# A change to a kernel

A Trainium2 kernel in raw Bass. Each change is traced through the code before it is run; then its result is given, and at the end why.

## The inputs

From the reference program:

~~~python
D_MODEL = 2048
BATCH = 1
SEQ = 512
DEPTH = 1
DEC_BATCH = 8
DEC_SEQ = 8
PAST_LEN = 512
PAGE_SIZE = 128
N_HEADS = 8
HEAD_DIM = 128
D_ATT = N_HEADS * HEAD_DIM
N_KV_HEADS = 2
GROUP = N_HEADS // N_KV_HEADS
IDX_HEADS = 16
IDX_DIM = 64
TOPK_MAX = 256
D_CONV = 1024
CONV_WIDTH = 31
N_META = 16
Q_BLOCK = 128
N_BRANCH = 2
DEEPNORM_ALPHA = (2.0 * DEPTH) ** 0.25
DEEPNORM_BETA = (8.0 * DEPTH) ** -0.25
LN_EPS = 1e-5
NEG = -1e30
IN_SPLITS = (D_ATT, N_KV_HEADS * HEAD_DIM, N_KV_HEADS * HEAD_DIM, IDX_HEADS * IDX_DIM, IDX_DIM,
             IDX_HEADS, D_ATT, 2 * D_CONV, D_CONV, N_BRANCH * D_MODEL)
D_IN = sum(IN_SPLITS)
kernel_name = 'dsa_conformer_gated_hybrid_step'
_drawn_inputs = setup_inputs
def setup_inputs(seed: int = 0) -> dict:
    key = jax.random.key(seed)
    ks = jax.random.split(key, 24)
    n_pages = PAST_LEN // PAGE_SIZE
    n_used = DEC_BATCH * n_pages
    n_phys = (n_used * 5 + 3) // 4
    f32 = jnp.float32
    nrm = lambda k, s: jax.random.normal(k, s, f32)
    page_table = jax.random.permutation(ks[6], n_phys)[:n_used].reshape(DEC_BATCH, n_pages).astype(jnp.int32)
    return {
        'x_prompt': nrm(ks[0], (BATCH, SEQ, D_MODEL)),
        'x_sample': nrm(ks[1], (DEC_BATCH, DEC_SEQ, D_MODEL)),
        'cache_k': nrm(ks[2], (n_phys, PAGE_SIZE, N_KV_HEADS, HEAD_DIM)),
        'cache_v': nrm(ks[3], (n_phys, PAGE_SIZE, N_KV_HEADS, HEAD_DIM)),
        'cache_idx_k': nrm(ks[4], (n_phys, PAGE_SIZE, IDX_DIM)),
        'state_conv': 0.5 * nrm(ks[5], (DEC_BATCH, CONV_WIDTH - 1, D_CONV)),
        'page_table': page_table,
        'meta_tokens': nrm(ks[7], (N_META, D_MODEL)),
        'w_in': nrm(ks[8], (D_MODEL, D_IN)) * D_MODEL ** -0.5,
        'ln_idx_g': 1.0 + 0.05 * nrm(ks[9], (IDX_DIM,)),
        'ln_idx_b': 0.02 * nrm(ks[10], (IDX_DIM,)),
        'w_dw': nrm(ks[11], (CONV_WIDTH, D_CONV)) * CONV_WIDTH ** -0.5,
        'b_dw': 0.02 * nrm(ks[12], (D_CONV,)),
        'ln_conv_g': 1.0 + 0.05 * nrm(ks[13], (D_CONV,)),
        'ln_conv_b': 0.02 * nrm(ks[14], (D_CONV,)),
        'w_att_out': nrm(ks[15], (D_ATT, D_MODEL)) * (D_ATT ** -0.5 * DEEPNORM_BETA),
        'w_conv_out': nrm(ks[16], (D_CONV, D_MODEL)) * (D_CONV ** -0.5 * DEEPNORM_BETA),
        'w_o': nrm(ks[17], (D_MODEL, D_MODEL)) * (D_MODEL ** -0.5 * DEEPNORM_BETA),
        'ln_post_g': 1.0 + 0.05 * nrm(ks[18], (D_MODEL,)),
        'ln_post_b': 0.02 * nrm(ks[19], (D_MODEL,)),
    }
def setup_inputs(seed=0):
    import zlib
    import numpy as np
    out = dict(_drawn_inputs(seed))
    spreads = {}
    factors = {'b_dw': 8.0, 'ln_conv_g': 8.0, 'ln_conv_b': 47.727, 'ln_post_b': 2.917, 'cache_k': 2.939}
    for name, (base, spread) in spreads.items():
        noise = np.random.default_rng([zlib.crc32(name.encode()), seed]).standard_normal(out[name].shape)
        drawn = base * np.exp(spread * noise) if base else spread * noise
        out[name] = __import__('jax').numpy.asarray(drawn.astype(out[name].dtype))
    for name, factor in factors.items():
        out[name] = (out[name] * factor).astype(out[name].dtype)
    return out
~~~

## The kernel

This version passes the check below. Parts that the changes do not touch are left out, as marked.

~~~python
from contextlib import ExitStack
import concourse.bass as bass
import numpy as np
# ... lines 4 to 9 stand in the diff
AX_X = mybir.AxisListType.X
ds = bass.ds
P = 128
D = 2048
SEQ = 512
META = 16
LP = SEQ + META
DB = 8
DS = 8
PAST = 512
PAGES = PAST // P
HEADS, DH, KVH = 8, 128, 2
GROUP = HEADS // KVH
IH, IDIM = 16, 64
DC = 1024
CW = 31
TAIL = CW - 1
ALPHA = 2.0 ** 0.25
EPS = 1e-5
TOK = LP + DB * DS
HALF = TOK // 2
OUTT = slice(META, TOK)
OUTW = TOK - META
OUTH = OUTW // 2
YROWS = [P, P, P, P, OUTW - 4 * P]
IQ0 = P
IQW = TOK - IQ0
KC = D // P
# ... lines 38 to 49 left out
TOP_P = min(256, SEQ // 4)
TOP_S = min(256, LS // 4)
# ... lines 52 to 57 stand in the diff
ZA_FIRST = N_CU - N_ZA
N_END = 117
C_OF = N_IQ
GT1 = N_ZA - N_GT
# ... lines 62 to 84 left out
        at = 4 * P + r if r < LAST else PAST + r % DS
# ... lines 86 to 102 left out
LANDED = landed_after()
def build(nc, x_prompt, x_sample, cache_k, cache_v, cache_idx_k, state_conv, page_table,
# ... lines 105 to 112 left out
    def at(name, shape, dt, offset):
        return nc.alloc_sbuf_tensor_at(name, shape, dt, offset=base + offset)
# ... lines 115 to 120 stand in the diff
    w_extra = at("w_extra", [P, 2, D], F32R, (TILES + 2) * D * 4)
    W0 = 2 * XB
    BL = KC * P * 4
# ... lines 124 to 129 stand in the diff
    qT = at("qT", [P, 8, TOK], F32, B0)
    iqT = at("iqT", [P, 8, TOK], F32, B0 + HB)
    zc = at("zc", [P, 8, TOK], F32, B0 + HB)
    vpage = at("vpage", [P, 4, PAGES, 2 * DH], F32, B0 + HB)
# ... lines 134 to 141 stand in the diff
    w_last = at("w_last", [P, 2, SHALF], F32, R0 + 5760)
    kv = at("kv", [P, TILES, 2 * KVH * DH], F32, R0 + 7104)
    v_new = at("v_new", [DS, DB // 2, KVH * DH], F32, R0 + 7104)
    scores_s = at("scores_s", [P, KVH, LP], F32, R0 + 13120)
# ... lines 146 to 152 left out
    tmp_gate = at("tmp_gate", [P, 2, OUTW], F32, S0 + 7264)
# ... lines 154 to 167 left out
    U = at("U", [P, 8, UW], F32, R0)
    tmp_lin = at("tmp_lin", [P, 2, TOK], F32, R0 + 27584)
    tmp_tanh = at("tmp_tanh", [P, 2, TOK], F32, R0 + 27584 + 4736)
# ... lines 171 to 177 left out
    M0 = B0 + 2 * XB
# ... lines 179 to 189 left out
    c_acc = at("c_acc", [P, TOK], F32, M0 + 3488)
    c_sum = at("c_sum", [P, TOK], F32, M0 + 3488 + 2368)
    c_rstd = at("c_rstd", [P, TOK], F32, M0 + 3488 + 4736)
    tailT = at("tailT", [P, 8, TAIL + DB * DS], F32, M0 + 3488 + 4736)
# ... lines 194 to 199 stand in the diff
    wcol = small[:, 48:56]
    top8 = small[:, 56:64]
# ... lines 202 to 205 left out
    half_b = small[:, 80:88]
    ymv = small[:, 112:114]
# ... lines 208 to 213 stand in the diff
        def sem(name):
            return ctx.enter_context(nc.semaphore(name))
        x_here = [sem(f"x_here{i}") for i in range(10)]
# ... lines 217 to 222 stand in the diff
        dw_here = sem("dw_here")
        pages_here = sem("pages_here")
        raw_here = [sem("raw_here0"), sem("raw_here1")]
        hi_ready = sem("hi_ready")
        lo_ready = sem("lo_ready")
        block_used = sem("block_used")
        xhi_ready = sem("xhi_ready")
        slice_used = sem("slice_used")
        xlo_ready = sem("xlo_ready")
# ... lines 232 to 241 left out
        tile_taken = sem("tile_taken")
# ... lines 243 to 300 left out
        conv_summed = sem("conv_summed")
# ... lines 302 to 339 left out
        def w_cols(c0, k0=0, kn=KC, width=P, w=w_in):
# ... lines 341 to 349 left out
        HEAD_UNITS = 3 * IH
# ... lines 351 to 356 left out
        unit_bank = [(4, 5, 6, 7, 1, 3)[u % 6] for u in range(HEAD_UNITS)]
# ... lines 358 to 367 left out
        Y_BANK = 4
# ... lines 369 to 375 left out
            return [(h0 + j, before + j, j // per, (j % per) * 2 * P) for j in range(nh)]
# ... lines 377 to 382 stand in the diff
            def buffer_free(n):
                sp.wait_ge(hi_ready, n - 1)
                sp.wait_ge(lo_ready, n - 1)
            def load_rows(n, w, k0, c0):
                if n >= 2:
                    buffer_free(n)
                sp.dma_start(raw[:, n % 2, :].rearrange("p (k c) -> p k c", k=4),
                             w[k0 * P:(k0 + 4) * P, c0:c0 + 512].rearrange("(k p) c -> p k c", p=P)
                             ).then_inc(raw_here[n % 2], 16)
            def load_tile(n, c0, buf):
                buffer_free(n)
                sp.dma_start(raw[:, buf, :].rearrange("p (k c) -> p k c", k=KC),
                             w_cols(c0).rearrange("(k p) c -> p k c", p=P)).then_inc(raw_here[buf], 16)
# ... lines 396 to 527 left out
            sp.dma_start(conv_prompt[0], u_tail[0:TAIL, :]).then_inc(tail_stored, 16)
# ... lines 529 to 532 left out
            def branch_pair(i):
                for b in range(2):
                    n = N_BR + 2 * i + b
                    buffer_free(n)
                    for c, w in ((0, w_att_out), (1, w_conv_out)):
                        sp.dma_start(raw[:, n % 2, c * DC:(c + 1) * DC].rearrange("p (k c) -> p k c", k=8),
                                     w[:, (2 * i + b) * P:(2 * i + b + 1) * P].rearrange("(k p) c -> p k c", p=P)
                                     ).then_inc(raw_here[n % 2], 16)
# ... lines 541 to 548 stand in the diff
                for g, dst in ((0, gate0), (1, gate1)):
# ... lines 550 to 555 left out
            sp.wait_ge(block_used, N_WO)
# ... lines 557 to 579 left out
        def _(pool):
            steps = [0]
            def link(ins):
                steps[0] += 1
                ins.then_inc(pool_step, 1)
                pool.wait_ge(pool_step, steps[0])
            def split_lo(n, buf, width=KC * P):
                pool.wait_ge(hi_ready, n + 1)
                nc.gpsimd.tensor_tensor(wlo[:, buf, 0:width], raw[:, buf, 0:width],
                                        whi[:, buf, 0:width].bitcast(F32), ALU.subtract).then_inc(lo_ready, 1)
            for k in range(8):
# ... lines 591 to 594 left out
                else:
                    pool.wait_ge(hi_ready, n + 1)
                nc.gpsimd.tensor_tensor(wlo[:, n, c], raw[:, n, c], whi[:, n, c].bitcast(F32), ALU.subtract
# ... lines 598 to 614 stand in the diff
                t, lin, q = tmp_tanh[:, s, OUTT], tmp_lin[:, s, OUTT], qT[:, j, OUTT]
                link(nc.gpsimd.tensor_tensor(t, t, lin, ALU.mult))
                link(nc.gpsimd.tensor_tensor(t, t, lin, ALU.add))
                pool.wait_ge(s_o_taken, 2)
                nc.gpsimd.tensor_tensor(q, q, t, ALU.mult).then_inc(za_used, 1)
            def silu_zc(n, j):
                pool.wait_ge(tile_taken, n - C_OF + 3)
# ... lines 622 to 624 left out
                nc.gpsimd.tensor_tensor(lin, t, lin, ALU.add).then_inc(zc_done, 1)
            def sum_conv(k):
                pool.wait_ge(conv_done, k + 1)
                sums = c_sum[:, LP:TOK].rearrange("p (b t) -> p b t", b=DB)
                before, before_s = c_sum[:, META:LP], sums
                if k == 1:
                    before, before_s = U[:, 0, TAIL + META:EXT], sample_cols(U, 0)[:, :, TAIL:]
# ... lines 632 to 652 stand in the diff
                                    ALU.subtract).then_inc(lo_ready, 1)
            src, dst = (N_END - 1) % 2, N_END % 2
# ... lines 655 to 660 left out
        def _(act):
            def split_hi(n, buf, landed, width=KC * P, first=False):
                act.wait_ge(raw_here[buf], landed)
                if not first:
                    act.wait_ge(block_used, n - 1)
                nc.scalar.activation(whi[:, buf, 0:width], raw[:, buf, 0:width], ACT.Copy).then_inc(hi_ready, 1)
            def tile_ps(b, width=OUTH):
                return ps[:, 2 * b:2 * b + 2, 0:width]
            def pairs(a):
                return a.rearrange("p (h t) -> p h t", h=2)
# ... lines 671 to 683 stand in the diff
                if k < 8:
                    n, q = divmod(k, 4)
                    c = slice(512 * q, 512 * q + 512)
                    act.wait_ge(first_here[3 * n + q] if q < 3 else raw_here[n], 16)
                    nc.scalar.activation(whi[:, n, c], raw[:, n, c], ACT.Copy
# ... lines 689 to 711 stand in the diff
                    act.wait_ge(idx_out, u + 1)
                    if u >= 8:
                        act.wait_ge(relu_used, u - 7)
# ... lines 715 to 721 stand in the diff
            nc.scalar.activation(ikiw[0:ROWS[4], 4, :], ps[0:ROWS[4], 5, 320:400], ACT.Copy).then_inc(ikiw_ready, 1)
            next_hi(N_IQ)
# ... lines 724 to 727 left out
            for t in range(TILES):
                act.wait_ge(kv_out, t + 1)
                nc.scalar.activation(kv[0:ROWS[t], t, :], ps[0:ROWS[t], KV_BANKS[t], :], ACT.Copy).then_inc(kv_ready, 1)
# ... lines 731 to 733 left out
            nc.scalar.activation(ikT2[:, 0:512], ps[:, 7, :], ACT.Copy).then_inc(turned_taken, 1)
# ... lines 735 to 744 left out
            for q in range(8):
# ... lines 746 to 761 left out
                if q == PROD_PAIRS + 1:
                    act.wait_ge(sums_out, PRODS)
                    s4 = bias[0:SROWS, bias_at[4] + PAD:]
                    nc.scalar.activation(s4[:, 0:512], ps[0:SROWS, 6, :], ACT.Copy).then_inc(last_scored, 1)
# ... lines 766 to 777 stand in the diff
                if 1 <= s <= GROUPS:
# ... lines 779 to 781 left out
                    for k in range(4):
# ... lines 783 to 788 left out
                        nc.scalar.activation(dst, src, ACT.Copy).then_inc(pT_ready, 1)
# ... lines 790 to 815 left out
            def exps(s):
# ... lines 817 to 823 left out
                if s == S_LAST:
                    act.wait_ge(last_max, 1)
                    nc.scalar.activation(probs_last[:, :], probs_last[:, :], ACT.Exp, bias=neg_max[:, 0:1],
                                         accum_out=exp_sum[:, 0:1]).then_inc(last_exp, 1)
                if s in (S_NEW[1], S_NEW[3]):
                    half = S_NEW.index(s) // 2
                    for g in range(KVH):
                        act.wait_ge(s_max, 2 * half + g + 1)
                        nc.scalar.activation(scores_s[:, g, 0:LS], scores_s[:, g, 0:LS], ACT.Exp,
                                             bias=neg_max[:, g:g + 1], accum_out=exp_sum[:, g:g + 1]).then_inc(s_exp, 1)
            for s in range(PAIRS):
# ... lines 835 to 841 stand in the diff
                            store_biases()
                        if s == GROUPS - 1:
                            load_biases_last()
                        if s == S_LAST:
# ... lines 846 to 897 stand in the diff
                                         ps[0:TAIL + DB * DS, 6:8, :], ACT.Copy).then_inc(tail_ready, 1)
            def normed(j):
# ... lines 900 to 903 left out
                nc.scalar.activation(tmp_lin[:, b, META:LP], U[:, j, TAIL + META:EXT], ACT.Identity,
                                     scale=half_g[:, j:j + 1], bias=half_b[:, j:j + 1])
                nc.scalar.activation(tmp_lin[:, b, LP:TOK].rearrange("p (b t) -> p b t", b=DB),
                                     sample_cols(U, j)[:, :, TAIL:], ACT.Identity,
                                     scale=half_g[:, j:j + 1], bias=half_b[:, j:j + 1]).then_inc(lin_ready, 1)
                act.wait_ge(lin_ready, j + 1)
# ... lines 910 to 929 stand in the diff
                    nc.scalar.activation(c_rstd[:, OUTT], c_sum[:, OUTT], ACT.Sqrt).then_inc(std_ready, 1)
# ... lines 931 to 939 stand in the diff
                    act.wait_ge(c_ready, k - 7)
                nc.scalar.activation(xhi[:, k, OUTT], qT[:, k, OUTT] if k < 8 else zc[:, k - 8, OUTT], ACT.Copy
                                     ).then_inc(xhi_ready, 1)
            for j in range(KC):
# ... lines 944 to 947 left out
                nc.scalar.activation(mhi[:, j, :], m_tmp[:, j % 2, :], ACT.Copy).then_inc(mhi_ready, 1)
# ... lines 949 to 972 left out
        def _(dve):
            steps = [0]
            def link(ins):
                steps[0] += 1
                ins.then_inc(dve_step, 1)
                dve.wait_ge(dve_step, steps[0])
            link(nc.vector.memset(ones[:, :], 1.0 / DC))
            dve.sem_inc(ones_ready, 1)
            link(nc.vector.memset(mv, 1.0))
            for k in range(KC):
# ... lines 983 to 988 stand in the diff
                r = ROWS[t]
                link(nc.vector.bn_stats(st[0:r, 6 * t:6 * t + 6], ikiw[0:r, t, 0:IDIM]))
                link(nc.vector.bn_aggr(mv[0:r, 2 * t:2 * t + 2], st[0:r, 6 * t:6 * t + 6]))
            var = mv.rearrange("p (t c) -> p t c", c=2)[:, :, 1]
            nc.vector.tensor_scalar(var, var, EPS, None, ALU.add).then_inc(ik_var, 1)
# ... lines 994 to 1174 left out
            with dve.Fori(0, 8) as j:
                row = U[:, ds(j, 1), :].rearrange("p a w -> p (a w)")
# ... lines 1177 to 1232 left out
            for j in range(8):
                row, new = U[:, j, :], sample_cols(U, j)[:, :, TAIL:]
# ... lines 1235 to 1244 left out
            nc.vector.tensor_scalar(c_sum[:, OUTT].rearrange("p (h t) -> p h t", h=2), ps[:, 4:6, 0:OUTH], EPS, None,
                                    ALU.add).then_inc(std_in, 1)
            dve.wait_ge(std_ready, 1)
            link(nc.vector.reciprocal(c_rstd[:, OUTT], c_rstd[:, OUTT]))
            for j in range(8):
                row, new = U[:, j, :], sample_cols(U, j)[:, :, TAIL:]
                some = row[:, TAIL + META:EXT]
                link(nc.vector.tensor_tensor(some, some, c_rstd[:, META:LP], ALU.mult))
                nc.vector.tensor_tensor(new, new, c_rstd[:, LP:TOK].rearrange("p (b t) -> p b t", b=DB), ALU.mult
                                        ).then_inc(n_ready, 1)
                if j >= 1:
# ... lines 1256 to 1262 stand in the diff
            def low_mixed(j):
                dve.wait_ge(mhi_ready, j + 1)
                nc.vector.tensor_tensor(mlo[:, j, :], m_tmp[:, j % 2, 0:SEQ], mhi[:, j, 0:SEQ].bitcast(F32),
                                        ALU.subtract).then_inc(mlo_ready, 1)
                nc.vector.tensor_tensor(mboth[:, j, DB * DS:], m_tmp[:, j % 2, SEQ:], mhi[:, j, SEQ:].bitcast(F32),
                                        ALU.subtract).then_inc(mlo_ready, 1)
            for j in range(KC):
                o = 4 * ((j + 1) % 2)
                dve.wait_ge(gate_here[j // 2], 32)
                dve.wait_ge(block_used, N_BR + j + 1)
# ... lines 1273 to 1284 left out
            for n in range(4):
                for i, t in enumerate(Y_ORDER if n == 3 else range(TILES)):
# ... lines 1287 to 1301 left out
                    if n == 3:
                        row = y[0:r, t, :]
# ... lines 1304 to 1317 left out
        def _(pe):
            mm = nc.tensor.matmul
            def block_ready(n):
                pe.wait_ge(lo_ready, n + 1)
            def rows_block(n, buf, act_hi, act_lo, k0, first, last, out_sem, empty=None, ready=True,
# ... lines 1323 to 1326 left out
                for t in some:
                    r = heights[t]
                    cols = slice(t * P, t * P + r)
# ... lines 1330 to 1344 left out
                    if t == TILES - 1:
                        ins.then_inc(block_used, 1)
                    elif last:
                        ins.then_inc(out_sem, 1)
            def tile_block(buf, bank, k0=0, kn=KC, t0=META, width=OUTH, each=None):
                w = [t[:, buf, :].rearrange("p (k c) -> p k c", k=KC) for t in (whi, wlo)]
                for k in range(k0, k0 + kn):
                    for half in range((TOK - t0) // width):
                        for m, (b, x) in enumerate(((0, xhi), (0, xlo), (1, xhi))):
                            ins = mm(ps[:, bank + half, 0:width], w[b][:, k, :],
                                     x[:, k, t0 + half * width:t0 + (half + 1) * width],
                                     start=(k == k0 and m == 0), stop=(k == k0 + kn - 1 and m == 2))
# ... lines 1357 to 1369 stand in the diff
            def tiles(n0, count, **cols):
                turns = count // 4
# ... lines 1372 to 1377 left out
            pe.wait_ge(ones_ready, 1)
            for _ in range(10):
                mm(ps[:, 7, 0:P], ones[:, :], ones[:, :], start=True, stop=True)
            for n in range(4):
                w = [t[:, n % 2, :].rearrange("p (k c) -> p k c", k=4) for t in (whi, wlo)]
                for k in range(4):
# ... lines 1384 to 1397 left out
                    pe.wait_ge(xlo_ready, 4 * n + k + 1)
                    for c in range(2 * KVH):
                        for m, (b, x) in enumerate(((0, xhi), (0, xlo), (1, xhi))):
                            for half in range(2):
# ... lines 1402 to 1419 stand in the diff
                for c in range(2 * KVH):
                    src = (kT[:, c, :] if c < KVH else vT[:, c - KVH, :])[:, t * P:t * P + ROWS[t]]
                    ins = nc.tensor.transpose(ps[0:ROWS[t], KV_BANKS[t], c * DH:(c + 1) * DH], src, ident)
# ... lines 1423 to 1426 left out
            for t in range(TILES):
# ... lines 1428 to 1434 stand in the diff
            pe.wait_ge(kv_ready, TILES)
# ... lines 1436 to 1443 left out
            def idx_units(u0, u1):
                for u in range(u0, u1):
                    h, i = head_units[u]
                    n = (i + 1) * P
                    half = slice(64 * (h % 2), 64 * (h % 2) + 64)
# ... lines 1449 to 1454 stand in the diff
            pe.wait_ge(turned_taken, 2)
# ... lines 1456 to 1537 left out
            def within_pair(s):
# ... lines 1539 to 1569 left out
                if s == O_LAST:
                    pe.wait_ge(last_pT_ready, 1)
                    for g in range(KVH):
                        g0 = KVH * DH + g * DH
                        cols = slice(64 * g, 64 * g + 64)
# ... lines 1575 to 1638 left out
            tiles(N_G2 + 4, 2)
            one_tile(N_BR - 2, 0)
# ... lines 1641 to 1647 stand in the diff
                                 x[:, k, META + half * OUTH:META + (half + 1) * OUTH],
                                 start=(k % 8 == 0 and m == 0), stop=(k % 8 == 7 and m == 2))
            ins.then_inc(block_used, 1)
            def branch(n, buf, o):
                block_ready(n)
                tile_block(buf, o, 0, 8)
                tile_block(buf, o + 2, 8, 8).then_inc(block_used, 1)
            pe.wait_ge(tile_taken, N_BR - C_OF + 2)
# ... lines 1656 to 1666 left out
            for t in Y_ORDER:
                rows_block(N_END - 3, (N_END - 3) % 2, mhi, mlo, 4, False, False, y_out, ready=(t == 0), some=(t,),
                           bank=Y_BANK)
                rows_block(N_END - 2, None, mhi, mlo, 8, False, False, y_out, ready=(t == 0), some=(t,), bank=Y_BANK,
                           halves=(w_extra[:, 0, :], w_extra[:, 1, :]))
                rows_block(N_END - 1, N_END % 2, mhi, mlo, 12, False, True, y_out, ready=False, some=(t,),
                           bank=Y_BANK, quarters=(t == 0))
# ... lines 1674 to 1706 left out
~~~

## The check

Each version is built for the chip and then run in the instruction-level simulator with its race detector on. The run must end, and the outputs must be finite and agree with the reference within bounds. A version can fail by a data race, a semaphore race, a deadlock, NaN or inf, wrong values, a read of memory that it has not written, or a refusal by the build. The simulator fills memory that was never written with NaN and refuses most reads of bytes that still belong to an earlier tile. The race detector takes semaphore waits and drains, with what follows from them, as order. Queue order serves between TensorE's matmuls and transposes, except in the row-tile case below; on another engine it does not order a compute instruction's write after an earlier compute instruction's read, whatever the distance. It also counts as data races, when nothing orders them, two engines on one PSUM bank and 32-partition quadrant, reads included; two matmuls from different row tiles of one tiling mode into one bank and quadrant; and two Pool instructions in which different Q7 cores both read or both write the same 16 partitions, the cores being counted from each operand's start partition. A wait on an engine's compute instruction covers its earlier compute instructions. Most reads of SBUF or PSUM bytes last written under another tensor's name are refused, padding included.

## Change 1, to the kernel above

~~~diff
--- before.py
+++ after.py
@@ -4,6 +4,8 @@
 from concourse import mybir
 F32 = mybir.dt.float32
 F32R = mybir.dt.float32r
+F16 = mybir.dt.float16
+BF16 = mybir.dt.bfloat16
 I32 = mybir.dt.int32
 ALU = mybir.AluOpType
 ACT = mybir.ActivationFunctionType
@@ -52,6 +54,11 @@
 EXT = TAIL + LP
 UW = EXT + DB * (TAIL + DS)
 N_KV, N_IK, N_IQ, N_Q, N_GT, N_ZA, N_CU, N_Z2, N_G2, N_BR, N_WO = 0, 4, 5, 13, 21, 45, 47, 71, 77, 85, 101
+EXP_MASK = 127 << 23
+EXP_ONE = 2.0 ** 23
+MARGIN = 2
+SCALE_UP = 2.0 ** (77 - MARGIN)
+SCALE_DOWN = 2.0 ** (50 + MARGIN)
 CHUNKS = 8
 CU_STEP = 3
 N_TAIL = N_G2 - 2
@@ -115,6 +122,7 @@
     XB = KC * TOK * 4
     xhi = at("xhi", [P, KC, TOK], F32R, 0)
     xlo = at("xlo", [P, KC, TOK], F32R, XB)
+    x16 = at("x16", [P, KC, 2, TOK], F16, 0)
     y = at("y", [P, TILES, D], F32, 0)
     post_g = at("post_g", [P, D], F32, TILES * D * 4)
     post_b = at("post_b", [P, D], F32, (TILES + 1) * D * 4)
@@ -124,6 +132,10 @@
     raw = at("raw", [P, 2, KC * P], F32, W0)
     whi = at("whi", [P, 2, KC * P], F32R, W0 + 2 * BL)
     wlo = at("wlo", [P, 2, KC * P], F32R, W0 + 4 * BL)
+    whi16 = at("whi16", [P, 2, KC * P], F16, W0 + 2 * BL)
+    wlo16 = at("wlo16", [P, 2, KC * P], F16, W0 + 4 * BL)
+    squares = at("squares", [P, KC * P], BF16, W0 + 3 * BL)
+    scaled = at("scaled", [P, KC * P], F32, W0 + 5 * BL)
     B0 = W0 + 6 * BL
     HB = 8 * TOK * 4
     xn = at("xn", [P, KC, TOK], F32, B0)
@@ -134,8 +146,11 @@
     dist_c = at("dist_c", [P, 2 * LP], F32, B0 + HB)
     idx_kT = at("idx_kT", [P, DB // 2, PAST], F32, B0 + HB + 4224)
     relus = at("relus", [P, 8, 4 * P], F32, B0)
-    idx_gb = at("idx_gb", [P, 2, IDIM], F32, B0 + 17408)
     R0 = B0 + 2 * HB
+    idx_gb = at("idx_gb", [P, 2, IDIM], F32, R0 + 6272)
+    ikw = at("ikw", [P, 2, KC * 80], F32R, R0 + 7104)
+    x_squares = at("x_squares", [P, KC, TOK], BF16, R0 + 17344)
+    first_squares = at("first_squares", [P, KC * P], BF16, R0 + 17344)
     kT = at("kT", [P, KVH, TOK], F32, R0)
     ik_new = at("ik_new", [P, DB * DS], F32, R0 + 4736)
     iq_last = at("iq_last", [P, IH // 2 * LAST], F32, R0 + 5248)
@@ -194,6 +209,10 @@
     yst = at("yst", [P, TILES, 24], F32, M0 + 3488 + 4736)
     m_tmp = at("m_tmp", [P, 2, OUTW], F32, M0 + 3488)
     ident = cst[:, C_ID:C_ID + P]
+    ones16 = at("ones16", [P, P], BF16, M0 + 11680)
+    few32 = at("few32", [P, 18], F32, M0 + 11936)
+    few16 = at("few16", [P, 4], BF16, M0 + 12032)
+    fewint = at("fewint", [P, 4], I32, M0 + 12064)
     st = small[:, 0:30]
     mv = small[:, 30:40]
     rs = small[:, 40:45]
@@ -208,6 +227,12 @@
     y_rstd = small[:, 114:119]
     wait_carrier = small[:, 124:125]
     wcol_last = small[:, 125:127]
+    w_sq, w_sq16 = few32[:, 0:2], few16[:, 0:2]
+    w_norm, w_scale, w_back = few32[:, 2:4], few32[:, 4:6], few32[:, 6:8]
+    x_sq, x_sq16 = few32[:, 8:9], few16[:, 2:3]
+    x_norm, x_scale, x_back = few32[:, 9:10], few32[:, 10:11], few32[:, 11:12]
+    w_half = fewint[:, 0:1]
+    x_half, x_inverse = fewint[:, 2:3], fewint[:, 3:4]
     with ExitStack() as ctx:
         ps_t = ctx.enter_context(nc.psum_tensor("ps", [P, 8 * 512], F32))
         ps = ps_t[:, :].rearrange("p (b n) -> p b n", b=8)
@@ -217,6 +242,11 @@
         ones_ready = sem("ones_ready")
         first_here = [sem(f"first_here{i}") for i in range(6)]
         first_hi = sem("first_hi")
+        squares_step = sem("squares_step")
+        x_norm_here = sem("x_norm_here")
+        norm_here = sem("norm_here")
+        scale_step = sem("scale_step")
+        x_scale_ready = sem("x_scale_ready")
         first_lo = sem("first_lo")
         consts_here = sem("consts_here")
         consts2_here = sem("consts2_here")
@@ -377,6 +407,15 @@
         def sample_cols(a, j):
             v = a[:, j, EXT:UW] if isinstance(j, int) else a[:, ds(j, 1), EXT:UW].rearrange("p a w -> p (a w)")
             return v.rearrange("p (b w) -> p b w", b=DB)
+        def norm_slot(n):
+            return (n - N_IQ) % 2
+        def norm_col(n):
+            return ps[:, 2 * norm_slot(n), 511:512]
+        def squares_at(n):
+            return 2 * (n - N_IQ) + 4
+        HALF_AT, SCALE_AT, SCALED_AT, INVERSE_AT, BACK_AT = 1, 2, 3, 4, 5
+        def scale_at(n, step):
+            return 5 * (n - N_IQ) + step
         block = ctx.enter_context(nc.Block())
         @block.sync
         def _(sp):
@@ -541,8 +580,8 @@
             branch_pair(0)
             for s in gate_stored:
                 sp.wait_ge(s, 16 * 16)
-            sp.wait_ge(xhi_ready, 2 * KC)
-            sp.wait_ge(xlo_ready, 2 * KC)
+            sp.wait_ge(xhi_ready, 3 * KC)
+            sp.wait_ge(xlo_ready, 3 * KC)
             for i in range(8):
                 if i:
                     branch_pair(i)
@@ -598,17 +637,44 @@
                                         ).then_inc(first_lo if q < 3 else lo_ready, 1)
             for n in range(2, N_IK):
                 split_lo(n, n % 2)
-            split_lo(N_IK, 0, KC * 80)
-            with pool.Fori(0, (N_Q + 2 - N_IQ) // 2) as i:
-                for b in range(2):
-                    split_lo(N_IQ + b + i * 2, (N_IQ + b) % 2)
+            pool.wait_ge(hi_ready, N_IK + 1)
+            nc.gpsimd.tensor_tensor(ikw[:, 1, :], raw[:, 0, 0:KC * 80], ikw[:, 0, :].bitcast(F32), ALU.subtract
+                                    ).then_inc(lo_ready, 1)
+            def split_scaled(n, times):
+                slot, buf = norm_slot(n), n % 2
+                scale, back = w_scale[:, slot:slot + 1], w_back[:, slot:slot + 1]
+                pool.wait_ge(norm_here, n - N_IQ + 1)
+                nc.gpsimd.tensor_scalar(w_half, w_norm[:, slot:slot + 1].bitcast(I32), 2.0 ** -24, None, ALU.mult
+                                        ).then_inc(scale_step, 1)
+                pool.wait_ge(scale_step, scale_at(n, HALF_AT))
+                nc.gpsimd.tensor_scalar(scale.bitcast(I32), w_half, -EXP_ONE, (204 - MARGIN) * EXP_ONE, ALU.mult, ALU.add
+                                        ).then_inc(scale_step, 1)
+                pool.wait_ge(scale_step, scale_at(n, SCALE_AT))
+                pool.wait_ge(lo_ready, n)
+                if n == N_IQ:
+                    pool.wait_ge(block_used, N_IK)
+                nc.gpsimd.tensor_scalar(scaled[:, :], raw[:, buf, :], scale, None, ALU.mult).then_inc(scale_step, 1)
+                pool.wait_ge(scale_step, scale_at(n, SCALED_AT))
+                pool.wait_ge(hi_ready, n + 1)
+                nc.gpsimd.tensor_tensor(wlo16[:, buf, :], scaled[:, :], whi16[:, buf, :], ALU.subtract
+                                        ).then_inc(lo_ready, 1)
+                pool.wait_ge(tile_taken, n - C_OF + 1)
+                nc.gpsimd.tensor_scalar(back.bitcast(I32), w_half, EXP_ONE, (50 + MARGIN) * EXP_ONE, ALU.mult, ALU.add
+                                        ).then_inc(scale_step, 1)
+                pool.wait_ge(scale_step, scale_at(n, INVERSE_AT))
+                nc.gpsimd.tensor_scalar(back, back, times, x_back, ALU.mult, ALU.mult).then_inc(scale_step, 1)
+            pool.wait_ge(x_scale_ready, 1)
+            for n in range(N_IQ, N_Q):
+                split_scaled(n, 1.0)
+            for n in range(N_Q, N_Q + 2):
+                split_scaled(n, DH ** -0.5)
             pool.wait_ge(relu_used, HEAD_UNITS)
             pool.wait_ge(hi_ready, N_Q + 3)
             nc.gpsimd.memset(qT[:, :, 0:META], 0.0).then_inc(q_cleared, 1)
-            with pool.Fori(0, (N_ZA - N_Q - 2) // 2) as i:
-                for b in range(2):
-                    split_lo(N_Q + 2 + b + i * 2, (N_Q + b) % 2)
-            split_lo(N_ZA, N_ZA % 2)
+            for n in range(N_Q + 2, N_GT):
+                split_scaled(n, DH ** -0.5)
+            for n in range(N_GT, N_ZA + 1):
+                split_scaled(n, 0.5)
             def silu_za(n, j):
                 pool.wait_ge(tile_taken, n - C_OF + 3)
                 s = j % 2
@@ -632,21 +698,24 @@
                 nc.gpsimd.tensor_tensor(c_sum[:, META:LP], before, U[:, k, TAIL + META:EXT], ALU.add)
                 link(nc.gpsimd.tensor_tensor(sums, before_s, sample_cols(U, k)[:, :, TAIL:], ALU.add))
             sum_after = {N_CU + CU_STEP * k + (9 if k < CHUNKS - 1 else 8): k for k in range(1, CHUNKS)}
-            for n in range(N_ZA, N_G2):
-                split_lo(n + 1, (n + 1) % 2)
-                if n in sum_after:
-                    sum_conv(sum_after[n])
-                if n == N_CU + CU_STEP * (CHUNKS - 1) + 8:
-                    pool.sem_inc(conv_summed, 1)
+            def silu(n):
                 path, j = kind_at(n)
                 if path == "za":
                     silu_za(n, j)
                 if path == "zc":
                     silu_zc(n, j)
-            with pool.Fori(0, (N_BR - N_G2) // 2) as i:
-                for b in range(2):
-                    split_lo(N_G2 + 1 + b + i * 2, (N_G2 + 1 + b) % 2)
-            for n in range(N_BR + 1, N_END - 2):
+            for n in range(N_ZA, N_G2):
+                split_scaled(n + 1, 0.5)
+                if n in sum_after:
+                    sum_conv(sum_after[n])
+                if n == N_CU + CU_STEP * (CHUNKS - 1) + 8:
+                    pool.sem_inc(conv_summed, 1)
+                if n > N_ZA:
+                    silu(n - 1)
+            silu(N_G2 - 1)
+            for n in range(N_G2 + 1, N_BR):
+                split_scaled(n, 0.5)
+            for n in range(N_BR, N_END - 2):
                 split_lo(n, n % 2)
             pool.wait_ge(hi_ready, N_END - 1)
             nc.gpsimd.tensor_tensor(w_extra[:, 1, :], raw[:, (N_END - 2) % 2, :], w_extra[:, 0, :].bitcast(F32),
@@ -671,13 +740,31 @@
             def flat(a, j, cols=OUTT):
                 return pairs(a[:, j, cols]) if isinstance(j, int) else \
                     a[:, ds(j, 1), cols].rearrange("p a (h t) -> p (a h) t", h=2)
-            def each_pair(n0, count, take):
-                with act.Fori(0, count // 2) as i:
-                    for b in range(2):
-                        n = n0 + b
-                        split_hi(n + 1 + i * 2, (n + 1) % 2, LANDED[n + 1] + i * 16)
-                        act.wait_ge(block_used, n + 1 + i * 2)
-                        take(i, b)
+            def square(n, out=squares):
+                slot = norm_slot(n)
+                act.wait_ge(raw_here[n % 2], LANDED[n])
+                nc.scalar.activation(out[:, :], raw[:, n % 2, :], ACT.Square, accum_out=w_sq[:, slot:slot + 1]
+                                     ).then_inc(squares_step, 1)
+                act.wait_ge(squares_step, squares_at(n) - 1)
+                nc.scalar.activation(w_sq16[:, slot:slot + 1], w_sq[:, slot:slot + 1], ACT.Copy).then_inc(squares_step, 1)
+            def take_norm(n):
+                slot = norm_slot(n)
+                nc.scalar.activation(w_norm[:, slot:slot + 1], norm_col(n), ACT.Copy).then_inc(norm_here, 1)
+            def scaled_hi(n):
+                slot = norm_slot(n)
+                act.wait_ge(block_used, n - 1)
+                act.wait_ge(scale_step, scale_at(n, SCALE_AT))
+                nc.scalar.activation(whi16[:, n % 2, :], raw[:, n % 2, :], ACT.Copy, scale=w_scale[:, slot:slot + 1]
+                                     ).then_inc(hi_ready, 1)
+            def tile_done(n):
+                if n + 2 < N_BR:
+                    square(n + 2)
+                act.wait_ge(block_used, n + 1)
+                if n + 2 < N_BR:
+                    take_norm(n + 2)
+                act.wait_ge(scale_step, scale_at(n, BACK_AT))
+            def back(n):
+                return w_back[:, norm_slot(n):norm_slot(n) + 1]
             for k in range(KC):
                 act.wait_ge(x_here[k if k < 8 else 6 + k // 4], 16)
                 nc.scalar.activation(xhi[:, k, :], xn[:, k, :], ACT.Copy).then_inc(xhi_ready, 1)
@@ -689,23 +776,43 @@
                                          ).then_inc(first_hi if q < 3 else hi_ready, 1)
             split_hi(2, 0, LANDED[2])
             split_hi(3, 1, LANDED[3])
-            split_hi(4, 0, LANDED[4], KC * 80)
+            act.wait_ge(raw_here[0], LANDED[N_IK])
+            nc.scalar.activation(ikw[:, 0, :], raw[:, 0, 0:KC * 80], ACT.Copy).then_inc(hi_ready, 1)
+            nc.scalar.activation(x_squares[:, :, :], xn[:, :, :], ACT.Square, accum_out=x_sq).then_inc(squares_step, 1)
+            act.wait_ge(squares_step, 1)
+            nc.scalar.activation(x_sq16, x_sq, ACT.Copy).then_inc(squares_step, 1)
+            square(N_IQ, first_squares)
             for c in range(2 * KVH):
                 if c < 2 * KVH - 1:
                     act.wait_ge(kvT_out, c + 1)
-                else:
+                if c == 0:
+                    nc.scalar.activation(x_norm, ps[:, 1, 511:512], ACT.Copy).then_inc(x_norm_here, 1)
+                    take_norm(N_IQ)
+                if c == 2 * KVH - 1:
                     act.wait_ge(block_used, N_IK)
                 dst = kT[:, c, :] if c < KVH else vT[:, c - KVH, :]
                 nc.scalar.activation(pairs(dst), ps[:, 2 * c:2 * c + 2, 0:HALF], ACT.Copy).then_inc(kvT_ready, 1)
             act.wait_ge(kvT_ready, 2 * KVH)
             act.sem_inc(tile_taken, 2)
-            split_hi(5, 1, LANDED[5])
+            scaled_hi(N_IQ)
+            act.wait_ge(x_scale_ready, 1)
+            def halved_x(k0, k1):
+                for k in range(k0, k1):
+                    if k < KC - 1:
+                        act.wait_ge(slice_used, k + 1)
+                    nc.scalar.activation(x16[:, k, 0, :], xn[:, k, :], ACT.Copy, scale=x_scale).then_inc(xhi_ready, 1)
+            halved_x(0, 2)
+            square(N_IQ + 1)
+            halved_x(2, 10)
             act.wait_ge(block_used, N_IK + 1)
+            take_norm(N_IQ + 1)
             nc.scalar.activation(pairs(ikiwT[:, :]), ps[0:80, 2:4, 0:HALF], ACT.Copy).then_inc(ikiwT_ready, 1)
+            halved_x(10, KC)
             scale = (IDIM ** -0.5) * (IH ** -0.5)
             def take_iq(j):
-                act.wait_ge(block_used, N_IQ + j + 1)
-                nc.scalar.activation(iqT[:, j, IQ0:TOK], ps[:, 2 * (j % 2), 0:IQW], ACT.Copy).then_inc(tile_taken, 1)
+                tile_done(N_IQ + j)
+                nc.scalar.activation(iqT[:, j, IQ0:TOK], ps[:, 2 * (j % 2), 0:IQW], ACT.Copy, scale=back(N_IQ + j)
+                                     ).then_inc(tile_taken, 1)
             def take_units(u0, u1):
                 for u in range(u0, u1):
                     n = (head_units[u][1] + 1) * P
@@ -715,7 +822,7 @@
                     nc.scalar.activation(relus[:, u % 8, 0:n], ps[:, unit_bank[u], 0:n], ACT.Relu, scale=scale
                                          ).then_inc(relu_ready, 1)
             def next_hi(n):
-                split_hi(n + 1, (n + 1) % 2, LANDED[n + 1])
+                scaled_hi(n + 1)
             act.wait_ge(ikiw_out, 1)
             nc.scalar.activation(ikiw[:, 0:4, :], ps[:, 5, 0:320].rearrange("p (t c) -> p t c", t=4), ACT.Copy
                                  ).then_inc(ikiw_ready, 1)
@@ -766,12 +873,13 @@
                     nc.scalar.activation(s4[:, 512:], ps[0:SROWS, 7, P:P + LAST], ACT.Copy).then_inc(last_scored, 1)
                 if q == 7:
                     nc.scalar.activation(v_hi[:, :, :], kv[:, 0:4, KVH * DH:], ACT.Copy).then_inc(v_hi_ready, 1)
-                act.wait_ge(block_used, n + 1)
-                nc.scalar.activation(flat(qT, q), tile_ps(q % 2), ACT.Copy, scale=DH ** -0.5).then_inc(tile_taken, 1)
+                tile_done(n)
+                nc.scalar.activation(flat(qT, q), tile_ps(q % 2), ACT.Copy, scale=back(n)).then_inc(tile_taken, 1)
             def take_gate(i, b):
                 if i:
                     act.wait_ge(gate_stored[b], i * 16)
-                nc.scalar.activation(pairs(tmp_gate[:, b, :]), tile_ps(b), ACT.Tanh, scale=0.5).then_inc(tile_taken, 1)
+                nc.scalar.activation(pairs(tmp_gate[:, b, :]), tile_ps(b), ACT.Tanh, scale=back(N_GT + b)
+                                     ).then_inc(tile_taken, 1)
                 act.wait_ge(tile_taken, N_GT - C_OF + b + 3 + i * 2)
                 act.dma_start(gates[i * 2 + b], tmp_gate[:, b, :]).then_inc(gate_stored[b], 16)
             def before_pair(s):
@@ -835,7 +943,7 @@
                 before_pair(s)
                 for b in range(2):
                     n = N_GT + 2 * s + b
-                    split_hi(n + 1, (n + 1) % 2, LANDED[n + 1])
+                    next_hi(n)
                     if b == 1:
                         exps(s)
                         if s == 1:
@@ -846,52 +954,52 @@
                             load_biases(0)
                         if s == S_NEW[1]:
                             load_biases(1)
-                    act.wait_ge(block_used, n + 1)
+                    tile_done(n)
                     take_gate(s, b)
             before_pair(PAIRS)
-            split_hi(N_ZA + 1, (N_ZA + 1) % 2, LANDED[N_ZA + 1])
+            next_hi(N_ZA)
             for t in gate_stored:
                 act.wait_ge(t, 16 * PAIRS)
             act.wait_ge(s_o_out, 2)
-            def take_za(j, b):
+            def take_za(j, b, back):
                 s = j % 2
                 if j >= 2:
                     act.wait_ge(za_used, j - 1)
-                nc.scalar.activation(flat(tmp_lin, s), tile_ps(b), ACT.Copy, scale=0.5)
-                nc.scalar.activation(flat(tmp_tanh, s), tile_ps(b), ACT.Tanh, scale=0.5).then_inc(tile_taken, 1)
-            def take_ga(j, b):
+                nc.scalar.activation(flat(tmp_lin, s), tile_ps(b), ACT.Copy, scale=back)
+                nc.scalar.activation(flat(tmp_tanh, s), tile_ps(b), ACT.Tanh, scale=back).then_inc(tile_taken, 1)
+            def take_ga(j, b, back):
                 if j == 0:
                     act.wait_ge(state_taken, 4)
                 row = U[:, j, :]
-                nc.scalar.activation(row[:, TAIL:TAIL + HALF], ps[:, 2 * b, 0:HALF], ACT.Copy, scale=0.5)
-                nc.scalar.activation(row[:, TAIL + HALF:EXT], ps[:, 2 * b + 1, 0:LP - HALF], ACT.Copy, scale=0.5)
+                nc.scalar.activation(row[:, TAIL:TAIL + HALF], ps[:, 2 * b, 0:HALF], ACT.Copy, scale=back)
+                nc.scalar.activation(row[:, TAIL + HALF:EXT], ps[:, 2 * b + 1, 0:LP - HALF], ACT.Copy, scale=back)
                 nc.scalar.activation(sample_cols(U, j)[:, :, TAIL:],
                                      ps[:, 2 * b + 1, LP - HALF:HALF].rearrange("p (b t) -> p b t", b=DB),
-                                     ACT.Copy, scale=0.5).then_inc(tile_taken, 1)
-            def take_gb(j, b):
-                nc.scalar.activation(pairs(zc[:, j, :]), tile_ps(b, HALF), ACT.Tanh, scale=0.5).then_inc(tile_taken, 1)
-            def take_zc(j, b):
+                                     ACT.Copy, scale=back).then_inc(tile_taken, 1)
+            def take_gb(j, b, back):
+                nc.scalar.activation(pairs(zc[:, j, :]), tile_ps(b, HALF), ACT.Tanh, scale=back).then_inc(tile_taken, 1)
+            def take_zc(j, b, back):
                 act.wait_ge(tailT_ready, j + 1)
                 if j >= 2:
                     act.wait_ge(zc_done, j - 1)
                 else:
                     act.wait_ge(za_used, CHUNKS - 1 + j)
-                nc.scalar.activation(flat(zc, j), tile_ps(b), ACT.Copy, scale=0.5)
-                nc.scalar.activation(flat(tmp_tanh, j % 2), tile_ps(b), ACT.Tanh, scale=0.5).then_inc(tile_taken, 1)
+                nc.scalar.activation(flat(zc, j), tile_ps(b), ACT.Copy, scale=back)
+                nc.scalar.activation(flat(tmp_tanh, j % 2), tile_ps(b), ACT.Tanh, scale=back).then_inc(tile_taken, 1)
             for n in range(N_ZA, N_G2):
                 if n > N_ZA:
-                    split_hi(n + 1, (n + 1) % 2, LANDED[n + 1])
-                act.wait_ge(block_used, n + 1)
+                    next_hi(n)
+                tile_done(n)
                 path, j = kind_at(n)
                 b = (n - N_ZA) % 2
                 if path == "za":
-                    take_za(j, b)
+                    take_za(j, b, back(n))
                 elif path == "ga":
-                    take_ga(j, b)
+                    take_ga(j, b, back(n))
                 elif path == "gb":
-                    take_gb(j, b)
+                    take_gb(j, b, back(n))
                 else:
-                    take_zc(j, b)
+                    take_zc(j, b, back(n))
                 if n == N_TAIL:
                     act.wait_ge(tail_out, 1)
                     nc.scalar.activation(u_tail[0:TAIL + DB * DS, :].rearrange("p (h c) -> p h c", h=2),
@@ -910,20 +1018,23 @@
                 nc.scalar.activation(U[:, j, OUTT], tmp_lin[:, b, OUTT], ACT.Tanh).then_inc(tanh_ready, 1)
             def take_late_gate(j):
                 b = j % 2
-                nc.scalar.activation(flat(tmp_tanh, b), tile_ps(b), ACT.Tanh, scale=0.5).then_inc(tile_taken, 1)
+                nc.scalar.activation(flat(tmp_tanh, b), tile_ps(b), ACT.Tanh, scale=back(N_G2 + j)).then_inc(tile_taken, 1)
                 act.wait_ge(tile_taken, N_G2 + j - C_OF + 3)
                 act.dma_start(gates[GT1 + j], tmp_tanh[:, b, OUTT]).then_inc(gate_stored[b], 16)
             act.wait_ge(zc_done, 8)
             for j in range(N_BR - N_G2):
                 n = N_G2 + j
-                split_hi(n + 1, (n + 1) % 2, LANDED[n + 1])
+                if n + 1 < N_BR:
+                    next_hi(n)
+                else:
+                    split_hi(n + 1, (n + 1) % 2, LANDED[n + 1])
                 for k in {4: (0, 1, 2), 5: (3, 4, 5), 6: (6, 7)}.get(j, ()):
                     normed(k)
                 b = j % 2
                 if j >= 2:
                     act.wait_ge(gate_stored[b], (GT1 + j) // 2 * 16)
                 if j < N_BR - N_G2 - 1:
-                    act.wait_ge(block_used, n + 1)
+                    tile_done(n)
                     take_late_gate(j)
                 if j == 3:
                     act.wait_ge(std_in, 1)
@@ -931,9 +1042,9 @@
                     act.wait_ge(tail_stored, 16 * (1 + DB))
             for k in range(KC):
                 if k < KC - 1:
-                    act.wait_ge(slice_used, k + 1)
+                    act.wait_ge(slice_used, KC + k)
                 else:
-                    act.wait_ge(block_used, N_BR)
+                    tile_done(N_BR - 1)
                     take_late_gate(N_BR - N_G2 - 1)
                     split_hi(N_BR + 1, (N_BR + 1) % 2, LANDED[N_BR + 1])
                 if k >= 8:
@@ -983,6 +1094,19 @@
                 dve.wait_ge(xhi_ready, k + 1)
                 nc.vector.tensor_tensor(xlo[:, k, :], xn[:, k, :], xhi[:, k, :].bitcast(F32), ALU.subtract
                                         ).then_inc(xlo_ready, 1)
+            link(nc.vector.memset(ones16[:, :], 1.0))
+            dve.sem_inc(ones_ready, 1)
+            dve.wait_ge(x_norm_here, 1)
+            link(nc.vector.tensor_scalar(x_half, x_norm.bitcast(I32), 1, EXP_MASK,
+                                         ALU.logical_shift_right, ALU.bitwise_and))
+            link(nc.vector.tensor_scalar(x_inverse, x_half, EXP_MASK, None, ALU.bitwise_xor))
+            link(nc.vector.tensor_scalar(x_back, x_half.bitcast(F32), SCALE_DOWN, None, ALU.mult))
+            link(nc.vector.tensor_scalar(x_scale, x_inverse.bitcast(F32), SCALE_UP, None, ALU.mult))
+            dve.sem_inc(x_scale_ready, 1)
+            for k in range(KC):
+                dve.wait_ge(xhi_ready, KC + k + 1)
+                nc.vector.scalar_tensor_tensor(x16[:, k, 1, :], xn[:, k, :], x_scale, x16[:, k, 0, :],
+                                               ALU.mult, ALU.subtract).then_inc(xlo_ready, 1)
             dve.wait_ge(ikiw_ready, 2)
             dve.wait_ge(dw_here, 16 * 3)
             for t in range(TILES):
@@ -1256,7 +1380,7 @@
                     branch_input(j - 1)
             branch_input(7)
             for k in range(KC):
-                dve.wait_ge(xhi_ready, KC + k + 1)
+                dve.wait_ge(xhi_ready, 2 * KC + k + 1)
                 src = qT[:, k, OUTT] if k < 8 else zc[:, k - 8, OUTT]
                 nc.vector.tensor_tensor(xlo[:, k, OUTT], src, xhi[:, k, OUTT].bitcast(F32), ALU.subtract
                                         ).then_inc(xlo_ready, 1)
@@ -1357,13 +1481,33 @@
                     if each is not None and k < k0 + kn - 1:
                         ins.then_inc(each, 1)
                 return ins
+            def halves_block(buf, bank, t0=META, width=OUTH, each=None, here=None):
+                w = [t[:, buf, :].rearrange("p (k c) -> p k c", k=KC) for t in (whi16, wlo16)]
+                for k in range(KC):
+                    if here is not None:
+                        pe.wait_ge(here, KC + k + 1)
+                    for half in range((TOK - t0) // width):
+                        for m, (b, x) in enumerate(((0, 0), (0, 1), (1, 0))):
+                            ins = mm(ps[:, bank + half, 0:width], w[b][:, k, :],
+                                     x16[:, k, x, t0 + half * width:t0 + (half + 1) * width],
+                                     start=(k == 0 and m == 0), stop=(k == KC - 1 and m == 2))
+                    if each is not None and k < KC - 1:
+                        ins.then_inc(each, 1)
+                return ins
+            def sum_squares(n0, i=0):
+                slot = norm_slot(n0)
+                pe.wait_ge(squares_step, squares_at(n0) + i * 4)
+                return mm(norm_col(n0), ones16[:, :], w_sq16[:, slot:slot + 1], start=True, stop=True)
             def one_tile(n0, b, i=0, **cols):
                 n = n0 + b
                 block_ready(n + i * 2)
                 pe.wait_ge(tile_taken, n - C_OF + 1 + i * 2)
                 if isinstance(n0, int) and N_CU <= n < N_G2 and kind_at(n)[0] in ("ga", "gb"):
                     cols = dict(t0=0, width=HALF)
-                tile_block(n % 2, 2 * b, **cols).then_inc(block_used, 1)
+                ins = halves_block(n % 2, 2 * b, **cols)
+                if n0 + b + 2 < N_BR:
+                    ins = sum_squares(n + 2, i)
+                ins.then_inc(block_used, 1)
             def tile_pair(n0, i, **cols):
                 for b in range(2):
                     one_tile(n0, b, i, **cols)
@@ -1402,18 +1546,25 @@
                                 ins = mm(ps[:, 2 * c + half, 0:HALF], w[b][:, k, c * DH:(c + 1) * DH],
                                          x[:, 4 * n + k, half * HALF:(half + 1) * HALF],
                                          start=(n == 0 and k == 0 and m == 0), stop=(n == 3 and k == 3 and m == 2))
+                        if n == 3 and k == 3 and c == 0:
+                            pe.wait_ge(ones_ready, 2)
+                            pe.wait_ge(squares_step, 2)
+                            mm(ps[:, 1, 511:512], ones16[:, :], x_sq16, start=True, stop=True)
+                            ins = sum_squares(N_IQ)
                         if n == 3 and k == 3 and c < 2 * KVH - 1:
                             ins.then_inc(kvT_out, 1)
                 ins.then_inc(block_used, 1)
             block_ready(N_IK)
             pe.wait_ge(kvT_ready, KVH)
-            w = [t[:, 0, 0:KC * 80].rearrange("p (k c) -> p k c", k=KC) for t in (whi, wlo)]
+            w = [ikw[:, b, :].rearrange("p (k c) -> p k c", k=KC) for b in range(2)]
             for k in range(KC):
                 for m, (b, x) in enumerate(((0, xhi), (0, xlo), (1, xhi))):
                     for half in range(2):
                         ins = mm(ps[0:80, 2 + half, 0:HALF], w[b][:, k, :], x[:, k, half * HALF:(half + 1) * HALF],
                                  start=(k == 0 and m == 0), stop=(k == KC - 1 and m == 2))
-            ins.then_inc(block_used, 1)
+                if k < KC - 1:
+                    ins.then_inc(slice_used, 1)
+            sum_squares(N_IQ + 1).then_inc(block_used, 1)
             pe.wait_ge(consts_here, 16)
             pe.wait_ge(kvT_ready, 2 * KVH)
             def turn_kv(t):
@@ -1428,7 +1579,7 @@
                 ins = nc.tensor.transpose(ps[0:ROWS[t], 5, 80 * t:80 * t + 80], ikiwT[:, t * P:t * P + ROWS[t]],
                                           cst[0:80, C_ID:C_ID + 80])
             ins.then_inc(ikiw_out, 1)
-            one_tile(N_IQ, 0, t0=IQ0, width=IQW)
+            one_tile(N_IQ, 0, t0=IQ0, width=IQW, here=xlo_ready)
             for t in range(2, TILES):
                 turn_kv(t)
             one_tile(N_IQ, 1, t0=IQ0, width=IQW)
@@ -1449,6 +1600,8 @@
                     pe.wait_ge(tile_taken, h // 2 + 1 + 2)
                     if unit_after[u]:
                         pe.wait_ge(relu_ready, unit_after[u])
+                    if unit_bank[u] == 2:
+                        pe.wait_ge(norm_here, N_Q + 1 - N_IQ + 1)
                     mm(ps[:, unit_bank[u], 0:n], iqT[half, h // 2, i * P:(i + 1) * P], ikT2[half, 0:n],
                        start=True, stop=True).then_inc(idx_out, 1)
             one_tile(N_IQ + 2, 0, t0=IQ0, width=IQW)
@@ -1641,7 +1794,7 @@
             one_tile(N_BR - 2, 1, each=slice_used)
             block_ready(N_BR)
             for k in range(KC):
-                pe.wait_ge(xlo_ready, KC + k + 1)
+                pe.wait_ge(xlo_ready, 2 * KC + k + 1)
                 for m, (b, x) in enumerate(((whi, xhi), (whi, xlo), (wlo, xhi))):
                     for half in range(2):
                         ins = mm(ps[:, 4 + 2 * (k // 8) + half, 0:OUTH], b[:, 1, k * P:(k + 1) * P],
~~~

### Trace

1. The diff, hunk by hunk.
 - Dtypes F16 and BF16. Constants EXP_MASK, EXP_ONE, MARGIN, SCALE_UP, SCALE_DOWN.
 - `x16` over `xhi`. `whi16`, `wlo16`, `squares`, `scaled` over the `whi`/`wlo` area.
 - `idx_gb` moved to R0+6272. `ikw`, `x_squares`, `first_squares` in R0. `ones16`, `few32`, `few16`, `fewint` after M0+11680.
 - Semaphores `squares_step`, `x_norm_here`, `norm_here`, `scale_step`, `x_scale_ready`. Helpers `norm_slot`, `norm_col` (banks 0 and 2, column 511), `squares_at`, `scale_at`.
 - SP: waits on `xhi_ready`/`xlo_ready` become 3*KC.
 - Pool: `ikw` low part; `split_scaled` replaces `split_lo` for blocks 5 to 100; silu calls come one block later.
 - ACT: `square`, `take_norm`, `scaled_hi`, `tile_done`, `halved_x`; scales come from `w_back`; `slice_used` wait becomes KC+k.
 - DVE: `ones16`, x scale, low half of `x16`; later wait becomes 2*KC+k+1.
 - PE: `halves_block`, `sum_squares`, `ikw` in the IK block, `norm_here` wait for bank 2, `xlo_ready` 2*KC+k+1.

2. Space and overlays. TOK=592, XB=37888, BL=8192, W0=75776, B0=124928, HB=18944, R0=162816, M0=200704. `fewint` ends at M0+12080 = 212784 bytes. Usable SBUF is 224-16 KiB, about 208 KiB, by the Trainium skill's SBUF page, so little remains even if `base` is small; `base` is left out. `x16` is 16*2*592*2 = 37888, exactly XB, and slice k of each covers the same 2368 bytes. `whi16` lies in `whi` buffer 0, `squares` in `whi` buffer 1, `wlo16` in `wlo` buffer 0, `scaled` in `wlo` buffer 1. `ikw` runs R0+7104 to R0+17344; `x_squares` ends at R0+36288, below M0. Whether an early load lands in these R0 bytes is in left-out lines.

3. Does `x16[k]` overwrite `xhi[k]` while the IK block reads it? `halved_x` waits `slice_used >= k + 1`, which IK increments after each k below 15. For k=15, `act.wait_ge(block_used, N_IK + 1)` precedes `halved_x(10, KC)`. DVE writes the other half after `xhi_ready >= KC + k + 1`. Closed by those waits. `iqT` over `xn` is safe too: tile 5 waits `xlo_ready >= KC + k + 1` for every k, so DVE's reads of `xn` precede `take_iq(0)`.

4. Norm columns. Tile widths are at most 464, so column 511 is free. `sum_squares(n + 2)` follows the last matmul of tile n in the same bank. Its `start=True` clears bits, not data, by the Trainium skill's PSUM page, and tile n's sums are complete. `take_norm` waits `block_used >= n + 1`, and tile n+2 waits for a `tile_taken` that ACT gives after `take_norm`. Both block 5 (bank 0) and the x norm (bank 1) follow the c=0 matmuls and precede `kvT_out`. Closed.

5. Start-up. ACT: x squares give `squares_step` 2, block 5 gives 4 (`squares_at(5)` = 4). PE waits 2, then 4, and raises `kvT_out`. ACT takes both norms. DVE gives `x_scale_ready`. Pool's `split_scaled(5)` passes `norm_here >= 1`, gives `scale_step` 1 and 2, waits `lo_ready >= 5` and `block_used >= 4`, gives 3. ACT's `scaled_hi(5)` waits `scale_step >= 2` and gives `hi_ready` 6. Pool passes `hi_ready >= 6`, gives `lo_ready` 6, then steps 4 and 5. In IK, PE needs `squares_step` 6, from `square(6)`, which needs only slices 1 and 2. The start-up runs.

6. Steady trip, n=10: ACT takes norm 10 in `tile_done(8)`, giving `norm_here` 6. Pool gives `scale_step` 26 and 27; `scaled_hi(10)` waits `scale_at(10, 2)` = 27 and gives `hi_ready` 11; Pool then continues to 30. So the new dependence is: Pool must enter `split_scaled(n)` before ACT can produce hi of block n. Formerly hi depended on the landed data and `block_used` only.

7. Is any Pool wait placed ahead of `split_scaled(n)` that needs hi of that same n? `split_scaled` runs for 5 to 12, then `for n in range(N_Q, N_Q + 2)` for 13 and 14. The unchanged lines follow: `pool.wait_ge(relu_used, HEAD_UNITS)`, `pool.wait_ge(hi_ready, N_Q + 3)`, and the `memset` of `qT`. Only then comes `for n in range(N_Q + 2, N_GT): split_scaled(...)`, beginning with 15.
 N_Q is 13, so the wait asks for `hi_ready >= 16`. Counting: blocks 0 and 1 give 2 (the q=3 piece of each), 2 and 3 give 4, IK gives 5, `scaled_hi(n)` gives n+1. Thus 14 gives 15, and 16 comes only from block 15.

8. Can ACT provide it? `scaled_hi(15)` has `act.wait_ge(scale_step, scale_at(n, SCALE_AT))` = 5*10+2 = 52. `scale_step` is incremented only in `split_scaled`, five times a block; after block 14 it stands at 5*9+5 = 50. Values 51 and 52 are the first two instructions of `split_scaled(15)`, behind Pool's wait for 16. ACT waits on Pool and Pool waits on ACT.
 Could a left-out line raise `hi_ready` once more? `split_scaled(14)` itself takes `hi_ready >= 15` as hi of block 14, and the numbering `n + 1` is used on both sides later, so an extra increment would break that convention. In the old code the wait was harmless: `split_hi(15)` did not need Pool to have begun block 15.

9. Could the cycle be avoided by schedule? No: both waits are on fixed counts in queue order. PE cannot run tile 15 without `lo_ready` 16, and SP cannot reuse its raw buffer.

10. Remaining places. `slice_used`: 15 from IK plus k+1 from tile 100 matches KC+k. `xlo_ready` 2*KC+k+1 follows three rounds of 16. `w_back` for n is rewritten after `tile_taken >= n - C_OF + 1` = n-4, which is 2 plus the take of tile n-2. `w_sq` reuse is covered by the wait in `square(n+1)`. At 101, `whi` buffer 1 replaces `squares` and `wlo` buffer 1 replaces `scaled`; the `squares_step` wait and Pool's INVERSE wait order them. These close.

11. Weighing: the tight top of SBUF and the R0 moves rest on unseen lines. The cycle at block 15 is certain on every schedule, and nothing before it was found to race. The forecast is a hang with Pool at `hi_ready >= 16` and ACT at `scale_step >= 52`.

Verdict before the run: it deadlocks (chance of passing: 3 in 100).

### Result

The version deadlocked.

~~~text
DeadlockException: Deadlock detected!
simulate(): machine quiescent with 22 timeline(s) still parked — deadlock:
  core 0 I-2673: parked on SemWait { wait: SyncWait { sync_type: semaphore, id: 130, ant_name: Some("hi_ready"), wait_mode: sem_ge_imm, wait_value: Some(16), wait_reg: None }, receive_overhead_ns: 35 }
  core 0 I-4219: parked on SemWait { wait: SyncWait { sync_type: semaphore, id: 121, ant_name: Some("scale_step"), wait_mode: sem_ge_imm, wait_value: Some(52), wait_reg: None }, receive_overhead_ns: 8 }
[cut]
~~~

## Trying a fix

Steps 7 and 8 found it: I-2673 is Pool's `hi_ready` wait for 16, I-4219 is ACT's `scale_step` wait for 52. The clear of `qT` must follow `split_scaled(15)`, keeping both waits, because an unseen line may need that order.

~~~diff
--- before.py
+++ after.py
@@ -669,8 +669,9 @@
             for n in range(N_Q, N_Q + 2):
                 split_scaled(n, DH ** -0.5)
+            split_scaled(N_Q + 2, DH ** -0.5)
             pool.wait_ge(relu_used, HEAD_UNITS)
             pool.wait_ge(hi_ready, N_Q + 3)
             nc.gpsimd.memset(qT[:, :, 0:META], 0.0).then_inc(q_cleared, 1)
-            for n in range(N_Q + 2, N_GT):
+            for n in range(N_Q + 3, N_GT):
                 split_scaled(n, DH ** -0.5)
             for n in range(N_GT, N_ZA + 1):
~~~

Pool now gives `scale_step` 51 and 52 before it waits for 16, so ACT can write block 15. Each block is still split once, and the clear keeps both its waits. The low half of block 15 no longer stands behind Pool's own `relu_used` wait, but it touches no `relus` bytes. The main risk is a later fault behind the deadlock: the delayed silu calls, the norm columns or the accuracy of the scaled halves. That leaves a moderate doubt. Chance of passing: 82 in 100.

The patched version deadlocked.

~~~text
DeadlockException: Deadlock detected!
simulate(): machine quiescent with 12 timeline(s) still parked — deadlock:
  Core 0: PE waits for ACT, ACT waits for PE.
  The program has branches, so an instruction said to be still to come may never run.
  Core 0: PE is stuck at I-12950 (Matmult, kernel.py:1501): squares_step (Sem118) is 86 and must be >= 88. ACT I-4823 (Activation, kernel.py:747) would add 1, but comes 1 instruction after I-4822, where ACT is stuck; 75 more instructions would add to it.
  Core 0: ACT is stuck at I-4822 (EventSemaphore, just before kernel.py:747): s_o_out (Sem201) is 1 and must be >= 2. PE I-12993 (Matmult, kernel.py:1747) would add 1, but comes 41 instructions after I-12950, where PE is stuck.
  Core 0: SP is stuck at I-2203 (EventSemaphore, just before kernel.py:433): hi_ready (Sem130) is 47 and must be >= 48. ACT I-4833 (Activation, kernel.py:758) wou
~~~

### A second try, on top of the first

The first fault is gone: `hi_ready` has reached 47, and a second deadlock that it hid now shows. PE is stuck at `squares_step` 86, wanting 88. `squares_at(n)` is 2 * (n - 5) + 4, so 88 is block 47, whose norm `one_tile` appends to tile 45. Its `square(47)` stands in ACT's `tile_done(45)`, but ACT first waits for `s_o_out >= 2`. PE gives that count 41 instructions after its stuck matmul. The message is cut in SP's line; SP waits for `hi_ready` 48 behind ACT. The change made tile 45 depend on ACT work behind that wait. The wait likely protects the bytes that `take_za` writes, so it must stay before `take_za(0)` but can follow `tile_done(N_ZA)`, which supplies the squares and needs only `block_used` 46 from PE.

~~~diff
--- before.py
+++ after.py
@@ -962,5 +962,4 @@
             for t in gate_stored:
                 act.wait_ge(t, 16 * PAIRS)
-            act.wait_ge(s_o_out, 2)
             def take_za(j, b, back):
                 s = j % 2
@@ -992,4 +991,6 @@
                     next_hi(n)
                 tile_done(n)
+                if n == N_ZA:
+                    act.wait_ge(s_o_out, 2)
                 path, j = kind_at(n)
                 b = (n - N_ZA) % 2
~~~

ACT now gives `squares_step` 87 and 88 before it asks for `s_o_out`, so PE can finish tile 45 and reach the instruction that raises it. `take_za(0)` still follows the wait. The same pattern may recur at `state_taken` or `tail_out`, whose producers are in left-out lines, or at `std_in`; each seems likely to come before the tile that needs the next squares. A race or an accuracy fault later in the run also remains possible. Chance of passing: 70 in 100.

The patched version passed the check.

The pass confirms that both cycles are gone; the first edit was shown to end its own in the second run, and the patched version was not run on a chip. It cures both. It gives up the early clear of `qT`, which could instead stand inside block 15's split, after its `SCALE_AT` step. "I-2673 is Pool's" is an inference: the message names no engine. Keeping both waits and guarding `take_za` rested on left-out lines.

## Why change 1 failed

The rule comes from the code: no increment may be queued behind a wait that needs it, directly or through another engine. Before the change `split_hi` needed nothing from Pool for its own block, and no tile on PE ended with a matmul that needed ACT's squares. A chip would hang too (not run), since the hang page of the Trainium skill lists unsatisfiable semaphore waits as a cause.

The trace in hindsight. The forecast was right and by the real cause; steps 7 and 8 decided it. The first message confirms the two wanted values, while the 50 comes from the code. Step 8 dismissed an unseen extra `hi_ready` increment by convention, and the parked waits settle that. Steps 1 and 10 misnumber the end of the scaled blocks: `N_BR` is 85, so they run from 5 to 84, the tile with `each=slice_used` is 84, and `split_lo` resumes at 85. Step 2's `base` and early loads rested on left-out lines; the patched version keeps those offsets and passed the check. The trace named no second fault: steps 6 and 10 did not look at `square(N_ZA + 2)` behind the `s_o_out` wait, so step 11 weighed only the cycle at block 15.

To carry over. When a change makes one engine's output for block n depend on another engine's steps for that block, recount every fixed semaphore wait queued on that second engine before those steps. Any such wait that needs, directly or through another engine, block n itself or something the first engine issues after it closes a cycle.
